# A change to a kernel

A Trainium2 kernel in raw Bass. Each change is traced through the code before it is run; then its result is given, and at the end why.

## The inputs

From the reference program:

~~~python
D_MODEL = 1024
BATCH = 1
SEQ = 256
DEPTH = 2
GRID_W = 64
CTX_LEN = 256
N_MIXERS = 2
N_HEADS = 16
HEAD_DIM = D_MODEL // N_HEADS
NA_KH = 8
NA_KW = 16
NA_QCB = NA_KW
NA_KCB = 2 * NA_KW
WA_KV_HEADS = 4
WA_GROUPS = N_HEADS // WA_KV_HEADS
WA_WINDOW = 128
WA_BLOCK = 128
D_FF = 2816
FFN_RES = 0.5
ROPE_BASE = 10000.0
N_MOD = 9
ALPHA = (2 * DEPTH) ** 0.25
BETA = (8 * DEPTH) ** -0.25
LN_EPS = 1e-5
NEG_INF = -1e30
N_NA_LAYERS = (DEPTH + 1) // 2
N_WA_LAYERS = DEPTH // 2
EPS = 1e-6
FFN_DIM = 1408
Q_BLOCK = 128
SB_HEADS = 4
SB_HEAD_DIM = 64
SB_WIDTH = SB_HEADS * SB_HEAD_DIM
ML_HEADS = 4
ML_HEAD_DIM = 128
ML_WIDTH = ML_HEADS * ML_HEAD_DIM
ML_CHUNK = 128
ML_CONV = 4
ML_FORGET_BIAS_LO = 3.0
ML_FORGET_BIAS_HI = 6.0
MLA_HEADS = 4
MLA_NOPE = 64
MLA_ROPE = 32
MLA_QK = MLA_NOPE + MLA_ROPE
MLA_V = 64
MLA_WIDTH = MLA_HEADS * MLA_V
MLA_Q_RANK = 256
MLA_KV_RANK = 128
ROPE_THETA = 10000.0
N_BRANCH = 3
N_IN = sum(w for _, w in SEGMENTS)
_drawn_inputs = setup_inputs
def setup_inputs(seed=0):
    out = dict(first_inputs(seed))
    for name, value in second_inputs(seed + 1).items():
        if name != "x":
            out[name + "_2"] = value
    return out
def setup_inputs(seed=0):
    import zlib
    import numpy as np
    out = dict(_drawn_inputs(seed))
    spreads = {}
    factors = {'b_mod': 4.81,
     'na_rpb': 8.0,
     'wa_sinks': 8.0,
     'ffn1_norm_2': 4.368,
     'mix_norm_2': 3.165,
     'ml_conv_b_2': 50.69,
     'ml_out_norm_2': 7.252,
     'mla_q_norm_2': 8.0,
     'mla_kv_norm_2': 8.0,
     'mla_q_gain_2': 8.0,
     'mla_k_gain_2': 8.0,
     'ffn2_norm_2': 5.486}
    for name, (base, spread) in spreads.items():
        noise = np.random.default_rng([zlib.crc32(name.encode()), seed]).standard_normal(out[name].shape)
        drawn = base * np.exp(spread * noise) if base else spread * noise
        out[name] = __import__('jax').numpy.asarray(drawn.astype(out[name].dtype))
    for name, factor in factors.items():
        out[name] = (out[name] * factor).astype(out[name].dtype)
    return out
~~~

## The kernel

This version passes the check below. Parts that the changes do not touch are left out, as marked.

~~~python
from contextlib import ExitStack
import numpy as np
import concourse.bass as bass
from concourse import mybir
P = 128
D = 1024
KC = D // P
S = 256
T2 = 2 * S
FF = 2816
HALF = FF // 2
FC = HALF // P
FF2 = 1408
NH = 16
HD = 64
GRID_W = 64
# ... lines 17 to 22 left out
START_CHUNKS = 2 * KC
ALPHA = 4 ** 0.25
ML_H, SB_H, MLA_H = 4, 4, 4
QK = 96
# ... lines 27 to 37 left out
    def up(self, label=None):
        self.n += 1
        if label is not None:
            self.book[(self.name, label)] = self.n
        return self.sem, 1
    def here(self):
        return self.sem, self.n
    def at(self, *label):
        label = label[0] if len(label) == 1 else label
        if (self.name, label) not in self.book:
            self.book.setdefault("missing", set()).add((self.name, label))
        return self.sem, self.book.get((self.name, label), 1)
def columns(*widths):
    at, out = 0, {}
# ... lines 52 to 72 left out
        at, n = cols[name]
# ... lines 74 to 151 left out
def build(nc, A, book):
# ... lines 153 to 156 left out
    def sb(name, shape, dt=F32, scope=ctx):
        return scope.enter_context(nc.sbuf_tensor(name, shape, dt))
# ... lines 159 to 169 left out
    scaled = sb("scaled", [P, 2, T2])
    full_u = sb("full_u", [P, 2, T2])
    rstd = sb("rstd", [P, T2])
# ... lines 173 to 197 left out
    u2hi = sb("u2hi", [P, KC, S], F32R, scope=block2)
    u2lo = sb("u2lo", [P, KC, S], F32R, scope=block2)
# ... lines 200 to 242 left out
        at, n = cols[name]
        return table[:, at:at + n]
    def vec2(l, name, k=0, n=1):
        at = VEC2[name][0] + k
        return v2[:, l, at:at + n]
# ... lines 248 to 259 left out
    block2_loaded = sem("block2_inputs_loaded")
# ... lines 261 to 264 left out
    PE_, ACT_, DVE_, POOL_ = tally("pe_step"), tally("act_step"), tally("dve_step"), tally("pool_step")
    N_INPUTS, N_BLOCK2 = 4, 4
    def plus(x, k, it):
        return x if it is None else x + k * it
# ... lines 269 to 276 left out
    def split_hi(act, u, it=None, early=False):
        if u >= n_units or (it is None and u in split_early and not early):
# ... lines 279 to 283 left out
    def split_lo(dve, u, it=None, early=False):
        if u >= n_units or (it is None and u in split_early and not early):
# ... lines 286 to 288 left out
        dve.tensor_tensor(wlo[u % 2][:, 0:n], raw[u % 2][:, 0:n], whi[u % 2][:, 0:n].bitcast(F32),
                          ALU.subtract).then_inc(lo_done, 1)
# ... lines 291 to 309 left out
    def feature_major(pe, u, half, chunks, x_hi, x_lo, T, out=None, arrived=None):
        out = banks[:, bank(u, half), 0:T] if out is None else out
        for n, k in enumerate(chunks):
            if arrived is not None:
                pe.wait_ge(*arrived(k))
            w_hi, w_lo = cols(whi, u, k, half * P, half * P + P), cols(wlo, u, k, half * P, half * P + P)
            pe.matmul(out, w_hi, x_hi[:, k, 0:T], start=(n == 0), stop=False)
            pe.matmul(out, w_hi, x_lo[:, k, 0:T], start=False, stop=False)
            mm = pe.matmul(out, w_lo, x_hi[:, k, 0:T], start=False, stop=(n == len(chunks) - 1))
        return mm
    def first_unit(pe, ph, s, x_hi, x_lo, T):
        u = ph.u0
        start_unit(pe, u)
        for k in range(KC):
            pe.wait_ge(*DVE_.at("u", s, k))
            for v in (u,):
                for half in range(2):
                    out = banks[:, bank(v, half), 0:T]
                    w_hi, w_lo = (cols(t, v, k, half * P, half * P + P) for t in (whi, wlo))
                    pe.matmul(out, w_hi, x_hi[:, k, 0:T], start=(k == 0), stop=False)
                    pe.matmul(out, w_hi, x_lo[:, k, 0:T], start=False, stop=False)
                    mm = pe.matmul(out, w_lo, x_hi[:, k, 0:T], start=False, stop=(k == KC - 1))
                    if k == KC - 1:
                        mm.then_inc(product, 1)
    def token_major(pe, u, out, tile, a, b, x_hi, x_lo):
        ts = slice(tile * P, tile * P + P)
        for k in range(KC):
            pe.matmul(out, x_hi[:, k, ts], cols(whi, u, k, a, b), start=(k == 0), stop=False)
            pe.matmul(out, x_hi[:, k, ts], cols(wlo, u, k, a, b), start=False, stop=False)
            mm = pe.matmul(out, x_lo[:, k, ts], cols(whi, u, k, a, b), start=False, stop=(k == KC - 1))
# ... lines 340 to 356 left out
    def mod_products(dve, n, it=None, source=None, ready=None):
        source = mod_slot[:, n % 2] if source is None else source
        ready = (mod_landed[n % 2], plus(16 * ((n - START_CHUNKS) // 2 + 1), 32, it)) if ready is None else ready
        dve.wait_ge(*ready)
        flat_mods = mods[:].rearrange("p l m v -> p (l m v)")
        junk = squares[:].rearrange("p a b -> p (a b)")
        for v in range(2):
            if n or v:
                dve.wait_ge(mod_done, plus(2 * n + v, 8, it))
            dve.scalar_tensor_tensor(junk, source, 1.0, crow[:, v], ALU.mult, ALU.mult,
                                     accum_out=flat_mods[:, bass.ds(2 * n + v + 8 * it, 1)] if it is not None
# ... lines 368 to 385 left out
    def vectors_dve(dve, chunks, *parts):
# ... lines 387 to 389 left out
        at = VEC1["b_mod"][0]
        bias = v1[:, at + first:at + last].rearrange("p (m o) -> p m o", o=1)
        dve.wait_ge(mod_done, 2 * last)
        for v in range(2):
            dve.tensor_tensor(mv[:, :, v:v + 1], mv[:, :, v:v + 1], bias, ALU.add).then_inc(*DVE_.up())
        dve.wait_ge(*DVE_.here())
        for what, s in zip(parts[0::2], parts[1::2]):
            l, j = s // 3, s % 3
            for v in range(2):
                s1, s0 = vS1[:, s, :, v], vS0[:, s, :, v]
                g, b = (v1[:, a + KC * (s - 1):a + KC * s] for a in (ag, ab)) if s else (None, None)
                if s == 6:
                    dve.tensor_copy(s1, g).then_inc(*DVE_.up())
                    dve.tensor_copy(s0, b).then_inc(*DVE_.up())
                    continue
                shift, scale, gated_by = (mods[:, l, (3 * j + m) * KC:(3 * j + m + 1) * KC, v] for m in range(3))
                if what == "gate":
                    dve.tensor_scalar(vG[:, s, :, v], gated_by, 1.0 if j == 1 else 0.5, None, ALU.mult)\
                        .then_inc(*DVE_.up())
                    continue
                dve.tensor_scalar(s1, scale, 1.0, None, ALU.add).then_inc(*DVE_.up())
                dve.wait_ge(*DVE_.here())
                if s == 0:
                    dve.tensor_copy(s0, shift).then_inc(*DVE_.up(("shift", v)))
                    continue
                dve.tensor_tensor(s0, b, s1, ALU.mult).then_inc(*DVE_.up())
                dve.wait_ge(*DVE_.here())
                dve.tensor_tensor(s0, s0, shift, ALU.add).then_inc(*DVE_.up())
# ... lines 418 to 435 left out
    def squares_act(act, s, T, source, ccs):
        for cc in ccs:
            act.wait_ge(*source(cc))
            if cc >= 2:
                act.wait_ge(*POOL_.at("sq sum", s, cc - 2))
            act.activation(squares[:, cc % 2, 0:T], h[:, cc, 0:T], ACT.Square).then_inc(*ACT_.up(("sq", s, cc)))
    def sums_pool(pool, s, T, source, mean):
        for cc in range(KC - 2):
            if mean:
                pool.wait_ge(*source(cc))
                if cc == 0:
                    pool.tensor_copy(sums[:, 0, 0:T], h[:, 0, 0:T]).then_inc(*POOL_.up(("sum", s, cc)))
                else:
                    pool.wait_ge(*POOL_.at("sum", s, cc - 1))
                    pool.tensor_tensor(sums[:, 0, 0:T], sums[:, 0, 0:T], h[:, cc, 0:T], ALU.add)\
                        .then_inc(*POOL_.up(("sum", s, cc)))
            pool.wait_ge(*ACT_.at("sq", s, cc))
            if cc == 0:
                pool.tensor_copy(sums[:, 1, 0:T], squares[:, 0, 0:T]).then_inc(*POOL_.up(("sq sum", s, cc)))
            else:
                pool.wait_ge(*POOL_.at("sq sum", s, cc - 1))
                pool.tensor_tensor(sums[:, 1, 0:T], sums[:, 1, 0:T], squares[:, cc % 2, 0:T], ALU.add)\
                    .then_inc(*POOL_.up(("sq sum", s, cc)))
    def means_pe(pe, s, T, source):
        def means(bank_, parts):
            for n, (ready, x) in enumerate(parts):
                pe.wait_ge(*ready)
# ... lines 463 to 465 left out
        if source is not None:
            means(4, [(POOL_.at("sum", s, KC - 3), sums[:, 0, 0:T])] + [(source(cc), h[:, cc, 0:T]) for cc in last])
        means(5, [(POOL_.at("sq sum", s, KC - 3), sums[:, 1, 0:T])]
              + [(ACT_.at("sq", s, cc), squares[:, cc % 2, 0:T]) for cc in last]).then_inc(*PE_.up(("means", s)))
    TAKES = {s: ph for s, ph in zip([x for x in range(6)] + list(range(7, 13)), after_norm)}
    def rstd_act(act, s, T, mean):
        if s in TAKES:
            split_hi(act, TAKES[s].u0 + 1, early=True)
        act.wait_ge(*PE_.at("means", s))
        if mean:
            act.activation(var[:, 0:T], banks[:, 4, 0:T], ACT.Square).then_inc(*ACT_.up(("mean2", s)))
            act.wait_ge(*DVE_.at("var", s))
            act.activation(var[:, 0:T], var[:, 0:T], ACT.Ln, bias=c("ln_eps")).then_inc(*ACT_.up())
        else:
            act.activation(var[:, 0:T], banks[:, 5, 0:T], ACT.Ln, bias=c("rms_eps")).then_inc(*ACT_.up())
        act.wait_ge(*ACT_.here())
        act.activation(rstd[:, 0:T], var[:, 0:T], ACT.Exp, scale=-0.5).then_inc(*ACT_.up(("rstd", s)))
    def centre_dve(dve, s, T):
        dve.wait_ge(*ACT_.at("mean2", s))
        dve.tensor_tensor(var[:, 0:T], banks[:, 5, 0:T], var[:, 0:T], ALU.subtract).then_inc(*DVE_.up())
        dve.wait_ge(*DVE_.here())
        dve.tensor_scalar(var[:, 0:T], var[:, 0:T], 0.0, None, ALU.max).then_inc(*DVE_.up(("var", s)))
        for cc in range(KC // 2):
            centre_chunk(dve, s, T, cc)
    def centre_chunk(dve, s, T, cc):
        dve.tensor_tensor(h[:, cc, 0:T], h[:, cc, 0:T], banks[:, 4, 0:T], ALU.subtract)\
            .then_inc(*DVE_.up(("centred", s, cc)))
    def layer_input_act(act, s, T, ready, scale, shift, x_hi, src=None):
# ... lines 494 to 534 stand in the diff
            else:
                pool.tensor_scalar(h[:, cc, 0:T], h[:, cc, 0:T], gA[:, s - 1, cc:cc + 1],
                                   bA[:, s - 1, cc:cc + 1], ALU.mult, ALU.add).then_inc(*POOL_.up(("h", s, cc)))
    def last_evicted(ph):
        return lambda cc: (evicted, ph.u0 + cc // 2 + 1)
    def scale1(s):
        return lambda cc, kind: vS1[:, s, cc, kind:kind + 1]
    def shift1(s):
        return lambda cc, kind: vS0[:, s, cc, kind:kind + 1]
    def norm1_dve(dve, s, T):
        if s in TAKES:
            split_lo(dve, TAKES[s].u0 + 1, early=True)
        centre_dve(dve, s, T)
        dve.wait_ge(*ACT_.at("rstd", s))
        for cc in range(KC + 1):
            if cc < KC:
                dve.wait_ge(*DVE_.at("centred", s, cc))
                dve.tensor_tensor(h[:, cc, 0:T], h[:, cc, 0:T], rstd[:, 0:T], ALU.mult)\
                    .then_inc(*DVE_.up(("n", s, cc)))
            if cc < KC // 2:
                centre_chunk(dve, s, T, cc + KC // 2)
            if cc and s < 6:
                low_dve(dve, s, T, cc - 1, uhi, ulo)
    def norm1_act(act, s, T):
        rstd_act(act, s, T, True)
        if s < 6:
            layer_input_act(act, s, T, lambda cc: DVE_.at("n", s, cc), scale1(s), shift1(s), uhi)
            return
        for cc in range(KC):
# ... lines 564 to 585 stand in the diff
            seen[name] = at
            at += ph.n
    WIDE = dict(hi=fhi, lo=flo, a=silu_a, full=hidden)
    NARROW = dict(hi=f2hi, lo=f2lo, a=silu_a2, full=hidden2)
    def ffn_in_pe(pe, name, s, T, x_hi, x_lo):
        ph = phases[name]
        def one(u, i, it):
            if ph in after_norm and u == ph.u0:
                first_unit(pe, ph, s, x_hi, x_lo, T)
                return
            start_unit(pe, u, it)
            for half in range(2):
                feature_major(pe, u, half, range(KC), x_hi, x_lo, T).then_inc(product, 1)
        sweep(pe, ph, one)
    def ffn_in_act(act, name, T, buf):
        ph = phases[name]
        def one(u, i, it):
            f = seen[name] + u - ph.u0
            split_hi(act, u + 1, it)
            act.wait_ge(product, plus(2 * u + 1, 4, it))
            if u >= 2:
# ... lines 607 to 609 left out
            act.copy(buf["hi"][:, i, 0:T], buf["full"][:, u % 2, 0:T]).then_inc(f_hi, 1)
        sweep(act, ph, one)
    def ffn_in_dve(dve, name, T, buf):
        ph = phases[name]
        def one(u, i, it):
# ... lines 615 to 620 left out
            dve.tensor_tensor(buf["full"][:, u % 2, 0:T], buf["a"][:, u % 2, 0:T], banks[:, bank(u, 1), 0:T],
                              ALU.mult).then_inc(evicted, 1)
            dve.wait_ge(f_hi, plus(f + 1, 2, it))
            dve.tensor_tensor(buf["lo"][:, i, 0:T], buf["full"][:, u % 2, 0:T],
                              buf["hi"][:, i, 0:T].bitcast(F32), ALU.subtract).then_inc(f_split, 1)
            if it is not None and name in MOD_FIRST:
# ... lines 627 to 630 left out
    def ffn_out_pe(pe, name, T, buf):
        ph, before = phases[name], seen[name.replace("out", "in")]
        for i in range(ph.n):
            start_unit(pe, ph.u0 + i)
            for half in range(2):
                feature_major(pe, ph.u0 + i, half, range(FC), buf["hi"], buf["lo"], T,
                              arrived=(lambda k: (f_split, before + k + 1)) if i + half == 0 else None)\
                    .then_inc(product, 1)
    def out_pe(pe, name, T, x_hi, x_lo, arrived):
        ph = phases[name]
        for i in range(ph.n):
            start_unit(pe, ph.u0 + i)
            for half in range(2):
                feature_major(pe, ph.u0 + i, half, range(KC), x_hi, x_lo, T,
                              arrived=arrived if i + half == 0 else None).then_inc(product, 1)
    def out_act(act, name, s=None, T=None):
        ph = phases[name]
        for i in range(ph.n):
            split_hi(act, ph.u0 + i + 1)
            if s is not None:
                squares_act(act, s, T, last_evicted(ph), (2 * i, 2 * i + 1))
    def out_dve(dve, name, T, gated_by, ready):
        ph = phases[name]
        for i in range(ph.n):
            u = ph.u0 + i
            split_lo(dve, u + 1)
            for half in range(2):
                cc = 2 * i + half
                dve.wait_ge(product, 2 * u + half + 1)
                if ready is not None:
                    dve.wait_ge(*ready(cc))
                for kind, a, b in kinds(T):
                    ins = dve.scalar_tensor_tensor(h[:, cc, a:b], banks[:, bank(u, half), a:b], gated_by(cc, kind),
                                                   h[:, cc, a:b], ALU.mult, ALU.add)
            ins.then_inc(evicted, 1)
# ... lines 666 to 668 left out
    def gate1(s):
        return lambda cc, kind: vG[:, s, cc, kind:kind + 1]
    def block1_ffn(engine, e, tag, s, T):
        after = dict(s=s + 1, T=T)
# ... lines 673 to 681 left out
        if engine == "dve":
            for half in range(2):
                ffn_in_dve(e, f"{tag}.in{half}", T, WIDE)
                out_dve(e, f"{tag}.out{half}", T, gate1(s),
                        last_evicted(phases[f"{tag}.out0"]) if half else lambda cc: POOL_.at("h", s, cc))
# ... lines 687 to 729 left out
    def attention_act(act, tag, tiles, y_hi):
        N = len(tiles)
        for n in range(N + 3):
            if n < N:
# ... lines 734 to 737 left out
                act.activation(probs(n)[:, 0:t["n"]], banks[:, score_bank(n), 0:t["n"]], ACT.Exp,
                               bias=small[:, n % 4:n % 4 + 1], accum_out=small[:, 4 + n % 4:5 + n % 4])\
                    .then_inc(*ACT_.up((tag, "exp", n)))
                if t["sink"] is not None:
                    act.activation(small[:, 8 + n % 4:9 + n % 4], t["sink"], ACT.Exp, bias=small[:, n % 4:n % 4 + 1])\
# ... lines 743 to 756 left out
    def attention_dve(dve, tag, tiles, y_hi, y_lo):
        N = len(tiles)
        for n in range(N + 4):
            if n < N:
# ... lines 761 to 764 left out
                if t["added"] is None:
                    dve.tensor_reduce(nmax, sc, AX.X, ALU.max, negate=True).then_inc(*DVE_.up((tag, "max", n)))
                else:
                    if t["added ready"] is not None:
                        dve.wait_ge(*t["added ready"])
                    w = t["added"].shape[-1]
                    part = sc[:, 0:w]
                    floor = NEG if t["sink"] is None else t["sink"]
                    if t["scale"] == 1.0:
                        dve.tensor_tensor_reduce(part, part, t["added"], 1.0, floor, ALU.add, ALU.max, nmax)\
                            .then_inc(*DVE_.up((tag, "added", n)))
                    else:
                        dve.scalar_tensor_tensor(part, part, t["scale"], t["added"], ALU.mult, ALU.add)\
# ... lines 778 to 786 left out
            if 1 <= n <= N:
# ... lines 788 to 791 left out
                if t["sink"] is not None:
                    dve.wait_ge(*ACT_.at(tag, "sink", m))
                    dve.tensor_tensor(total, total, small[:, 8 + m % 4:9 + m % 4], ALU.add).then_inc(*DVE_.up())
# ... lines 795 to 799 left out
            if n >= 4 and tiles[n - 4]["last"]:
# ... lines 801 to 803 left out
                dve.tensor_tensor(y_lo[:, t["chunk"], 0:w], banks[:, 6 + t["group"] % 2, 0:w],
                                  y_hi[:, t["chunk"], 0:w].bitcast(F32), ALU.subtract)\
                    .then_inc(*DVE_.up((tag, "out", t["group"])))
    def na_tiles():
        tiles = []
        for hd in range(NH):
            ck, p0 = hd // 2, HD * (hd % 2)
            for t in range(4):
                k0 = 0 if t < 2 else S
                tiles.append(dict(
                    q=qT[p0:p0 + HD, ck, t * P:(t + 1) * P], k=kT[p0:p0 + HD, ck, k0:T2], n=T2 - k0,
                    added=na_bias[:, hd % 2, t * S:(t + 1) * S] if t < 2 else None, scale=1.0,
# ... lines 816 to 818 left out
                tiles[-1]["added ready"] = POOL_.at("bias", hd) if t == 0 else None
# ... lines 820 to 848 left out
        for what, T in (("q", Tq), ("k", T2)):
# ... lines 850 to 867 left out
    def qkv_act(act, tag, Tq):
        for what, T, dst, scale in (("q", Tq, qT, HD ** -0.5), ("k", T2, kT, 1.0)):
            ph = phases[f"{tag}.{what}"]
            for i in range(ph.n):
                u = ph.u0 + i
                split_hi(act, u + 1)
                for half in range(2):
                    act.wait_ge(product, 2 * u + half + 1)
                    ins = act.activation(dst[:, 2 * i + half, 0:T], banks[:, bank(u, half), 0:T], ACT.Copy, scale=scale)
                ins.then_inc(evicted, 1)
        ph = phases[f"{tag}.v"]
        for i in range(ph.n):
            u = ph.u0 + i
            split_hi(act, u + 1)
            for half in range(2):
                act.wait_ge(product, 2 * u + half + 1)
                ins = act.copy(vv[:, 2 * half:2 * half + 2, i * 256:(i + 1) * 256],
                               banks[:, bank(u, half), :].rearrange("p (t n) -> p t n", t=2))
            ins.then_inc(evicted, 1)
# ... lines 887 to 899 left out
    def wa_rope_pe(pe):
        for j in range(10):
            src = qT[:, j, 0:S] if j < KC else kT[:, j - KC, 0:S]
# ... lines 903 to 907 left out
    def wa_rope_dve(dve):
        qkv_done(dve, "L1")
        dve.wait_ge(window_loaded, 16)
        for j in range(10):
# ... lines 912 to 917 left out
            dve.tensor_tensor(x, x, t, ALU.add).then_inc(*DVE_.up(("rotated", j)))
    def bias_pool(pool):
        pool.wait_ge(mod_done, 2 * (MOD_FIRST["L0.v"] + KC))
        for hd in range(NH + 1):
# ... lines 922 to 925 left out
            if hd >= 1:
                m = hd - 1
                pool.wait_ge(bias_loaded[m % 2], 16 * (m // 2 + 1))
                bias = na_bias[:, m % 2, :].rearrange("p (r c) -> p r c", c=GRID_W)
                mask = c("na_mask").rearrange("p (o c) -> p o c", o=1).to_broadcast([P, T2 // GRID_W, GRID_W])
                pool.tensor_tensor(bias, bias, mask, ALU.add)\
                    .then_inc(*POOL_.up(("bias", m)))
# ... lines 933 to 950 left out
    def z_act(act, l):
        ph = phases[f"M{l}.z"]
        for i in range(ph.n):
# ... lines 954 to 959 left out
            for half in range(2):
                ps = banks[:, bank(u, half), 0:S]
                act.wait_ge(product, 2 * u + half + 1)
                if i == 0:
                    act.wait_ge(*DVE_.at("sbq bias"))
                    ins = act.activation(sbq[:, half], ps, ACT.Identity, scale=HD ** -0.5, bias=vec2(l, "b_sbq", half))
                elif i == 1:
                    ins = act.activation(sbk[:, half], ps, ACT.Identity, bias=vec2(l, "b_sbk", half))
                elif i < 7:
                    cc = 2 * (i - 3) + half
                    ins = act.activation(conv_in[:, cc, 3:], ps, ACT.Identity, bias=vec2(l, "b_mlqk", cc))
                elif i < 11:
                    cc = 2 * (i - 9) + half
                    ins = act.activation(osig[:, cc], ps, ACT.Sigmoid, bias=vec2(l, "b_mlo", cc))
                elif i == 11:
                    ins = act.activation(cq[:, half], ps, ACT.Identity, bias=vec2(l, "b_cq", half))
                elif half == 0:
                    ins = act.activation(cq[:, 2], ps, ACT.Identity, bias=vec2(l, "b_ckv"))
                else:
                    ins = act.activation(kr[HD:QK, :], banks[HD:QK, bank(u, 1), 0:S], ACT.Identity,
                                         bias=vec2(l, "b_kr")[HD:QK])
            if i < 12:
                ins.then_inc(evicted, 1)
            else:
                ins.then_inc(*ACT_.up(("kr", l)))
    def conv_dve(dve, l, tap):
        for cc in range(KC):
            x, w = conv_in[:, cc, tap:tap + S], vec2(l, "conv_w", 8 * tap + cc)
            if tap == 0:
                dve.wait_ge(*POOL_.at("conv pad", l))
# ... lines 990 to 997 left out
    def z_dve(dve, l):
        ph = phases[f"M{l}.z"]
        for i in range(ph.n):
# ... lines 1001 to 1004 left out
            if i in (2, 7, 8):
                for tile in range(2):
# ... lines 1007 to 1009 left out
                    ins = dve.tensor_tensor(dst, banks[:, bank(u, tile), 0:256], rows2[:, l, at:at + 256], ALU.add)
                ins.then_inc(evicted, 1)
            if 8 <= i < 12:
                conv_dve(dve, l, i - 8)
            if i == 12:
                dve.wait_ge(*ACT_.at("kr", l))
                at = ROW2["b_if"][0]
                for tile in range(2):
                    ins = dve.tensor_tensor(iff[:, tile], banks[:, bank(u, 1), 256 + 8 * tile:264 + 8 * tile],
                                            rows2[:, l, at:at + 8], ALU.add)
                ins.then_inc(evicted, 1)
# ... lines 1021 to 1059 left out
    def sb_act(act, l):
# ... lines 1061 to 1066 left out
        for r in range(2):
            e = sb_bufs(r)[2]
            act.wait_ge(*ACT_.at("sb abs", l, r))
            act.activation(e, e, ACT.Exp, scale=-1.0).then_inc(*ACT_.up(("sb e", l, r)))
        for r in range(2):
            e = sb_bufs(r)[2]
            act.wait_ge(*ACT_.at("sb e", l, r))
            act.activation(e, e, ACT.Ln, bias=c("one")).then_inc(*ACT_.up(("sb ln", l, r)))
# ... lines 1075 to 1081 left out
    def sb_dve(dve, l):
        mask = c("sb_mask")
        for r in range(2):
            z, later, e, keep, zl, w = sb_bufs(r)
            dve.wait_ge(*ACT_.at("sb ln", l, r))
            dve.scalar_tensor_tensor(keep, z, 0.0, e, ALU.max, ALU.add).then_inc(*DVE_.up())
            dve.wait_ge(*DVE_.here())
            dve.tensor_tensor(zl, z, keep, ALU.subtract).then_inc(*DVE_.up())
# ... lines 1090 to 1093 left out
        for r in range(2):
            z, later, e, keep, zl, w = sb_bufs(r)
            dve.wait_ge(*PE_.at("sb later", l, r))
            dve.tensor_tensor(zl, later, zl, ALU.add).then_inc(*DVE_.up(("sb logw", l, r)))
# ... lines 1098 to 1108 left out
    LF, CUM, FTOT, R_, M_, RMAX, NEGM, EXPARG, EXPS, DEN, RDEN, SS, MNEW, ABS = 0, 1, 2, 3, 4, 5, 6, 7, 9, 11, 13, 14, 15, 16
# ... lines 1110 to 1162 left out
    def ml_act(act, l):
# ... lines 1164 to 1168 left out
        act.activation(ab, ab, ACT.Exp, scale=-1.0).then_inc(*ACT_.up())
        act.wait_ge(*ACT_.here())
        act.activation(ab, ab, ACT.Ln, bias=c("one")).then_inc(*ACT_.up(("ml ln", l)))
# ... lines 1172 to 1182 left out
        for hd in range(4):
            act.activation(full_u[:, 0, hd * P:(hd + 1) * P], banks[:, 0, hd * P:(hd + 1) * P], ACT.Copy,
                           scale=slot(EXPS)[:, hd:hd + 1]).then_inc(*ACT_.up(("ml k end", l)))
        act.wait_ge(*DVE_.at("ml m masked", l))
        for j in range(8):
            w = flat(w_buf)[:, j * P:(j + 1) * P]
            act.activation(w, w, ACT.Exp, bias=slot(R_)[:, j:j + 1]).then_inc(*ACT_.up(("ml w", l)))
        act.wait_ge(*PE_.at("ml state", l))
        act.copy(full_u[:, 1, :], banks[:, 1, :]).then_inc(*ACT_.up())
        act.copy(slot(ABS)[:, 0:4], banks[:, 2, 0:4]).then_inc(*ACT_.up(("ml state", l)))
        act.wait_ge(*DVE_.at("ml ss", l))
        act.activation(slot(SS), slot(SS), ACT.Ln, scale=1 / 128, bias=c("rms_eps")).then_inc(*ACT_.up())
        act.wait_ge(*ACT_.here())
        act.activation(slot(SS), slot(SS), ACT.Exp, scale=-0.5).then_inc(*ACT_.up(("ml rms", l)))
        for hd in range(4):
            act.wait_ge(*DVE_.at("ml y", l, hd))
            act.copy(yhi[:, 2 + hd, :], flat(w_buf)[:, hd * S:(hd + 1) * S]).then_inc(*ACT_.up(("ml y hi", l, hd)))
    def ml_dve(dve, l):
        tt, up = dve.tensor_tensor, DVE_.up
# ... lines 1202 to 1207 left out
        tt(tc(slot(R_)), iff[:, :, 0:4], tc(slot(CUM)), ALU.subtract).then_inc(*up())
# ... lines 1209 to 1217 left out
        for j in range(8):
            tt(wb[:, j], rows[:, j], causal, ALU.add).then_inc(*up())
# ... lines 1220 to 1228 left out
        tt(args[:, 0:4], slot(FTOT)[:, 0:4], slot(MNEW)[:, 0:4], ALU.subtract).then_inc(*up())
        dve.wait_ge(*DVE_.here())
        tt(args[:, 0:4], args[:, 0:4], slot(R_)[:, 0:4], ALU.add).then_inc(*up())
        tt(args[:, 4:8], slot(MNEW)[:, 0:4], slot(M_)[:, 4:8], ALU.subtract).then_inc(*up())
# ... lines 1233 to 1240 left out
        for j in range(8):
            tt(wb[:, j], rows[:, j], c("causal_t"), ALU.add).then_inc(*up(("ml m masked", l)))
# ... lines 1243 to 1254 left out
        for hd in range(4):
            dve.scalar_tensor_tensor(nb[:, 4 + hd], banks[:, 3, hd * P:(hd + 1) * P], w_inter[:, hd:hd + 1],
                                     nb[:, 4 + hd], ALU.mult, ALU.add).then_inc(*up())
# ... lines 1258 to 1260 left out
        tt(den[:, 4:8], den[:, 4:8], den[:, 8:12], ALU.add).then_inc(*up())
# ... lines 1262 to 1275 left out
        dve.tensor_reduce(slot(SS), wb, AX.X, ALU.add).then_inc(*up(("ml ss", l)))
# ... lines 1277 to 1280 left out
        for hd in range(5):
# ... lines 1282 to 1285 left out
            if hd:
                g = hd - 1
                dve.wait_ge(*ACT_.at("ml y hi", l, g))
# ... lines 1289 to 1322 left out
    def mla_act(act, l):
# ... lines 1324 to 1326 left out
        act.activation(var[:], banks[:, 0, :], ACT.Ln, bias=c("rms_eps")).then_inc(*ACT_.up())
        act.wait_ge(*ACT_.here())
        act.activation(rstd[:], var[:], ACT.Exp, scale=-0.5).then_inc(*ACT_.up(("mla rms", l)))
# ... lines 1330 to 1335 left out
        act.wait_ge(*POOL_.at("mla kr", l))
# ... lines 1337 to 1340 left out
        act.activation(rot, ms, ACT.Ln, bias=c("rms_eps")[0:QK]).then_inc(*ACT_.up())
        act.wait_ge(*ACT_.here())
        act.activation(rot, rot, ACT.Exp, scale=-0.5).then_inc(*ACT_.up(("mla head rms", l)))
        attention_act(act, f"M{l}", mla_tiles(), yhi)
    def mla_dve(dve, l):
        up = DVE_.up
# ... lines 1347 to 1365 left out
        dve.tensor_tensor(qk[0:QK], qk[0:QK], rot, ALU.add).then_inc(*up(("mla rotated", l)))
        attention_dve(dve, f"M{l}", mla_tiles(), yhi, ylo)
    def mix_pool(pool, l):
        ph = phases[f"M{l}.ffn0.out0"]
        pool.wait_ge(evicted, ph.u0 + ph.n)
        pool.memset(conv_in[:, :, 0:3], 0.0).then_inc(*POOL_.up(("conv pad", l)))
        z_done(pool, l)
        pool.wait_ge(*ACT_.at("kr", l))
        for hd in range(4):
            pool.wait_ge(*POOL_.here())
            pool.tensor_copy(qk[HD:QK, 4 + hd, :], kr[HD:QK, :]).then_inc(*POOL_.up(("mla kr", l)))
    def rope_tables_dve(dve):
        ang, turns, red = sums[0:QK, 0, 0:S], sums[0:QK, 1, 0:S], (squares[0:QK, 0, 0:S], squares[0:QK, 1, 0:S])
        up, TURN, MAGIC = DVE_.up, 2 * np.pi, float(1.5 * 2 ** 23)
# ... lines 1380 to 1382 left out
        dve.wait_ge(block2_loaded, 16 * N_BLOCK2)
# ... lines 1384 to 1387 left out
        for j, quarter in enumerate((0.0, 0.25)):
            r = red[j]
            dve.tensor_scalar(turns, ang, float(1 / TURN), quarter, ALU.mult, ALU.add).then_inc(*up())
            dve.wait_ge(*DVE_.here())
            dve.tensor_scalar(turns, turns, MAGIC, None, ALU.add).then_inc(*up())
            dve.wait_ge(*DVE_.here())
            dve.tensor_scalar(turns, turns, MAGIC, None, ALU.subtract).then_inc(*up())
            dve.wait_ge(*DVE_.here())
            dve.scalar_tensor_tensor(r, turns, -first, ang, ALU.mult, ALU.add).then_inc(*up())
            for x in (second, third):
                dve.wait_ge(*DVE_.here())
                dve.scalar_tensor_tensor(r, turns, -x, r, ALU.mult, ALU.add).then_inc(*up())
            dve.wait_ge(*DVE_.here())
            dve.tensor_scalar(r, r, float(quarter * TURN), 3.1415925, ALU.add, ALU.min).then_inc(*up())
            dve.wait_ge(*DVE_.here())
            dve.tensor_scalar(r, r, -3.1415925, None, ALU.max).then_inc(*up("reduced"))
        for l in range(2):
            b = vec2(l, "b_sbq", 0, 2)
            dve.tensor_scalar(b, b, HD ** -0.5, None, ALU.mult).then_inc(*up("sbq bias"))
# ... lines 1407 to 1415 left out
    def merge_pe(pe, l):
# ... lines 1417 to 1421 left out
        def one(u, j, it):
            start_unit(pe, u, it, per=4)
            for half in range(2):
                if j < 3:
                    feature_major(pe, u, half, range(KC), u2hi, u2lo, S).then_inc(product, 1)
                    continue
# ... lines 1428 to 1437 left out
    def merge_act(act, l):
        def one(u, j, it):
            split_hi_merge(act, u + 1, it)
            if j == 3:
                for half in range(2):
                    act.wait_ge(merged_full, 16 * l + 2 * half + 2 + 4 * it)
                    ins = act.copy(mhi[:, 2 * it + half, :], gated[:, half, 0, :])
                    ins.then_inc(merged_hi, 1)
# ... lines 1446 to 1448 left out
            for half in range(2):
                act.wait_ge(product, 2 * u + half + 1 + 8 * it)
                at = VEC2["b_gates"][0] + 8 * j + half
                ins = act.activation(gate[:, 2 * j + half, :], banks[:, bank(u, half), 0:S], ACT.Sigmoid,
                                     bias=v2[:, l, bass.ds(at + 2 * it, 1)])
            ins.then_inc(evicted, 1)
# ... lines 1455 to 1459 left out
    def merge_dve(dve, l):
        def one(u, j, it):
            dve.wait_ge(hi_done, u + 2 + 4 * it)
            v = (u + 1) % 2
            dve.tensor_tensor(wlo[v][:, 0:KC * 256], raw[v][:, 0:KC * 256], whi[v][:, 0:KC * 256].bitcast(F32),
                              ALU.subtract).then_inc(lo_done, 1)
# ... lines 1466 to 1468 left out
            for half in range(2):
                dve.wait_ge(product, 2 * u + half + 1 + 8 * it)
                for b in range(3):
                    src = banks[:, bank(u, half), b * S:(b + 1) * S] if b < 2 else banks[:, 4 + half, 0:S]
                    ins = dve.tensor_tensor(gated[:, half, b, :], gate[:, 2 * b + half, :], src, ALU.mult)
                    if b < 2 or half == 0:
                        ins.then_inc(gated_done, 1)
                    else:
                        ins.then_inc(evicted, 1)
            for half in range(2):
                dve.wait_ge(merged_hi, 8 * l + half + 1 + 2 * it)
                dve.tensor_tensor(mlo[:, 2 * it + half, :], gated[:, half, 0, :],
                                  mhi[:, 2 * it + half, :].bitcast(F32), ALU.subtract).then_inc(merged_lo, 1)
        merge_loop(dve, l, one)
    def merge_pool(pool, l):
        pool.wait_ge(*POOL_.here())
        u = phases[f"M{l}.merge"].u0 + 3
        with pool.Fori(0, 4) as it:
            for half in range(2):
# ... lines 1488 to 1491 left out
                pool.tensor_tensor(gated[:, half, 0, :], gated[:, half, 0, :], gated[:, half, 1, :], ALU.add)\
                    .then_inc(merged_full, 1)
                pool.wait_ge(merged_full, 16 * l + 2 * half + 1 + 4 * it)
                pool.tensor_tensor(gated[:, half, 0, :], gated[:, half, 0, :], gated[:, half, 2, :], ALU.add)\
# ... lines 1496 to 1498 left out
    def _(sp):
# ... lines 1500 to 1504 left out
        for name, ph in phases.items():
            if name in ("M0.z", "M1.z"):
# ... lines 1507 to 1511 left out
                continue
# ... lines 1513 to 1517 left out
    def _(pe):
# ... lines 1519 to 1533 left out
        for l in range(2):
            s = 7 + 3 * l
            means_pe(pe, s, S, None)
            ffn_in_pe(pe, f"M{l}.ffn0.in0", s, S, u2hi, u2lo)
# ... lines 1538 to 1546 left out
            ffn_in_pe(pe, f"M{l}.ffn1.in0", s + 2, S, u2hi, u2lo)
            ffn_out_pe(pe, f"M{l}.ffn1.out0", S, NARROW)
    @block.scalar
    def _(act):
        start_act(act)
        act.wait_ge(*DVE_.at("shift", 1))
        layer_input_act(act, 0, T2, None, scale1(0), shift1(0), uhi)
# ... lines 1554 to 1570 left out
        for dst, src in ((k2, "const2"), (v2, "vec2"), (rows2, "rows2"), (positions, "positions")):
            act.dma_start(dst[:], A[src]).then_inc(block2_loaded, 16)
        squares_act(act, 7, S, lambda cc: ACT_.at("h", 6, cc), range(KC))
        for l in range(2):
            s = 7 + 3 * l
            if l == 0:
                act.wait_ge(block2_loaded, 16 * N_BLOCK2)
            norm2_act(act, s, l, "ffn1_norm", u2hi)
            ffn_in_act(act, f"M{l}.ffn0.in0", S, NARROW)
            out_act(act, f"M{l}.ffn0.out0", s + 1, S)
            norm2_act(act, s + 1, l, "mix_norm", u2hi)
# ... lines 1582 to 1589 left out
            norm2_act(act, s + 2, l, "ffn2_norm", u2hi)
# ... lines 1591 to 1593 left out
    def _(dve):
        mod_start_dve(dve)
        split_lo(dve, 0)
        split_lo(dve, 1, early=True)
        for cc in range(KC):
            low_dve(dve, 0, T2, cc, uhi, ulo)
        block1_ffn("dve", dve, "L0.ffn0", 0, T2)
        norm1_dve(dve, 1, T2)
        qkv_dve(dve, "L0")
        attention_dve(dve, "L0", na_tiles(), uhi, ulo)
        out_dve(dve, "L0.wo", T2, gate1(1), lambda cc: POOL_.at("h", 1, cc))
        norm1_dve(dve, 2, T2)
        block1_ffn("dve", dve, "L0.ffn1", 2, T2)
        norm1_dve(dve, 3, T2)
        block1_ffn("dve", dve, "L1.ffn0", 3, T2)
        norm1_dve(dve, 4, T2)
        qkv_dve(dve, "L1")
        wa_rope_dve(dve)
        attention_dve(dve, "L1", wa_tiles(), uhi, ulo)
        out_dve(dve, "L1.wo", S, gate1(4), lambda cc: POOL_.at("h", 4, cc))
        norm1_dve(dve, 5, S)
        block1_ffn("dve", dve, "L1.ffn1", 5, S)
# ... lines 1616 to 1626 stand in the diff
            sb_dve(dve, l)
            ml_dve(dve, l)
# ... lines 1629 to 1669 stand in the diff
def units(w, chunks=None):
    w = np.asarray(w)
    K, N = w.shape[-2:]
    w = w.reshape(-1, K // P, P, N // 256, 256)
    return np.ascontiguousarray(w.transpose(0, 3, 2, 1, 4)).reshape(-1, P, K // P * 256)
def by_partition(v):
    v = np.asarray(v)
    return v.reshape(-1, P).T
def lay_out(a):
    n = {k: np.asarray(v) for k, v in a.items()}
    c1, cw, c2 = const_arrays()
    out = {"const1": c1, "const_wa": cw, "const2": c2}
    tokens = np.concatenate([n["x"][0], n["ctx"][0]], 0)
    out["x"] = tokens.reshape(T2, KC, P).transpose(2, 1, 0)
    out["crow"] = np.broadcast_to(np.stack([n["c"][0], n["c_ctx"]]), (P, 2, D))
    out["vec1"] = np.concatenate([by_partition(n[k]) for k in ("b_mod", "ln_g", "ln_b")], 1)
    out["wa_sinks"] = np.broadcast_to(n["wa_sinks"], (P, NH))
    out["w_mod"] = n["w_mod"].transpose(0, 2, 1).reshape(MOD_CHUNKS, P, D)
    def ffn_in(w, hidden):
        w = w.reshape(-1, D, 2, hidden // P, P).transpose(0, 1, 3, 2, 4).reshape(-1, D, 2 * hidden)
# ... lines 1690 to 1736 left out
    out["vec2"] = np.stack(vec, 1)
# ... lines 1738 to 1743 left out
def kernel(**inputs):
# ... lines 1745 to 1748 left out
    for _ in range(2):
        nc = bacc.Bacc("TRN2", target_bir_lowering=False, num_devices=1)
        A, arrays = {}, {}
        for name, a in laid.items():
            arrays[f"in_{name}"] = a
            A[name] = nc.dram_tensor(f"in_{name}", a.shape, mybir.dt.from_np(a.dtype), kind="ExternalInput").ap()
        A["out"] = nc.dram_tensor("out", (P, KC, S), F32, kind="ExternalOutput").ap()
# ... lines 1756 to 1760 left out
~~~

## The check

Each version is built for the chip and then run in the instruction-level simulator with its race detector on. The run must end, and the outputs must be finite and agree with the reference within bounds. A version can fail by a data race, a semaphore race, a deadlock, NaN or inf, wrong values, a read of memory that it has not written, or a refusal by the build. The simulator fills memory that was never written with NaN and refuses most reads of bytes that still belong to an earlier tile. The race detector takes semaphore waits and drains, with what follows from them, as order. Queue order serves between TensorE's matmuls and transposes, except in the row-tile case below; on another engine it does not order a compute instruction's write after an earlier compute instruction's read, whatever the distance. It also counts as data races, when nothing orders them, two engines on one PSUM bank and 32-partition quadrant, reads included; two matmuls from different row tiles of one tiling mode into one bank and quadrant; and two Pool instructions in which different Q7 cores both read or both write the same 16 partitions, the cores being counted from each operand's start partition. A wait on an engine's compute instruction covers its earlier compute instructions. Most reads of SBUF or PSUM bytes last written under another tensor's name are refused, padding included.

## Change 1, to the kernel above

~~~diff
--- before.py
+++ after.py
@@ -494,41 +494,32 @@
         for cc in range(KC):
             if ready is not None:
                 act.wait_ge(*ready(cc))
-            x = h[:, cc] if src is None else src[:, cc % 2]
+            x = h[:, cc] if src is None else src(cc)
             for kind, a, b in kinds(T):
                 args = dict(scale=scale(cc, kind)) | ({} if shift is None else dict(bias=shift(cc, kind)))
                 act.activation(x_hi[:, cc, a:b], x[:, a:b], ACT.Identity, **args)\
                     .then_inc(*ACT_.up(("u hi", s, cc)))
-    def full_pool(pool, s, T, ready, scale, shift, src=None):
-        for cc in range(KC):
-            pool.wait_ge(*ready(cc))
+            if shift is None:
+                continue
             if cc >= 2:
-                pool.wait_ge(*DVE_.at("u", s, cc - 2))
-            x = h[:, cc] if src is None else src[:, cc % 2]
+                act.wait_ge(*DVE_.at("u", s, cc - 2))
             for kind, a, b in kinds(T):
-                if shift is None:
-                    ins = pool.tensor_scalar(full_u[:, cc % 2, a:b], x[:, a:b], scale(cc, kind), None, ALU.mult)
-                else:
-                    ins = pool.tensor_scalar(full_u[:, cc % 2, a:b], x[:, a:b], scale(cc, kind), shift(cc, kind),
-                                             ALU.mult, ALU.add)
-            ins.then_inc(*POOL_.up(("full", s, cc)))
-    def full1_pool(pool, s, T, T_residual=None):
-        ready = (lambda cc: DVE_.at("shift", 1)) if s == 0 else (lambda cc: DVE_.at("n", s, cc))
-        full_pool(pool, s, T, ready, scale1(s), shift1(s))
-        residual_pool(pool, s, T_residual or T)
-    def full2_pool(pool, s, l, name):
-        if l == 0:
-            pool.wait_ge(block2_loaded, 16 * N_BLOCK2)
-        full_pool(pool, s, S, lambda cc: DVE_.at("n", s, cc), lambda cc, kind: vec2(l, name, cc), None, src=scaled)
+                act.activation(full_u[:, cc % 2, a:b], x[:, a:b], ACT.Identity, scale=scale(cc, kind),
+                               bias=shift(cc, kind)).then_inc(*ACT_.up(("full", s, cc)))
     def low_dve(dve, s, T, cc, x_hi, x_lo):
-        dve.wait_ge(*ACT_.at("u hi", s, cc))
-        dve.wait_ge(*POOL_.at("full", s, cc))
+        dve.wait_ge(*ACT_.at("full", s, cc))
         dve.tensor_tensor(x_lo[:, cc, 0:T], full_u[:, cc % 2, 0:T], x_hi[:, cc, 0:T].bitcast(F32),
                           ALU.subtract).then_inc(*DVE_.up(("u", s, cc)))
+    def normed(cc):
+        return (scaled, full_u)[cc // 2 % 2][:, cc % 2]
+    def low2_dve(dve, s, l, name, cc, x_hi, x_lo):
+        dve.wait_ge(*ACT_.at("u hi", s, cc))
+        dve.scalar_tensor_tensor(x_lo[:, cc, 0:S], normed(cc)[:, 0:S], vec2(l, name, cc),
+                                 x_hi[:, cc, 0:S].bitcast(F32), ALU.mult, ALU.subtract)\
+            .then_inc(*DVE_.up(("u", s, cc)))
     def residual_pool(pool, s, T):
-        pool.wait_ge(*POOL_.at("full", s, KC - 1))
         for cc in range(KC):
-            pool.wait_ge(*ACT_.at("u hi", s, cc))
+            pool.wait_ge(*ACT_.at("full", s, cc))
             if s == 0:
                 pool.tensor_scalar(h[:, cc, 0:T], h[:, cc, 0:T], ALPHA, None, ALU.mult)\
                     .then_inc(*POOL_.up(("h", s, cc)))
@@ -564,22 +555,21 @@
             act.wait_ge(*DVE_.at("n", s, cc))
             act.activation(h[:, cc, 0:T], h[:, cc, 0:T], ACT.Identity, scale=vS1[:, s, cc, 0:1],
                            bias=vS0[:, s, cc, 0:1]).then_inc(*ACT_.up(("h", s, cc)))
-    def norm2_dve(dve, s, x_hi, x_lo):
+    def norm2_dve(dve, s, l, name, x_hi, x_lo):
         split_lo(dve, TAKES[s].u0 + 1, early=True)
         dve.wait_ge(*ACT_.at("rstd", s))
         for cc in range(KC + 1):
             if cc < KC:
-                if cc >= 2:
-                    dve.wait_ge(*ACT_.at("u hi", s, cc - 2))
-                    dve.wait_ge(*POOL_.at("full", s, cc - 2))
-                dve.tensor_tensor(scaled[:, cc % 2, 0:S], h[:, cc, 0:S], rstd[:, 0:S], ALU.mult)\
+                if cc >= 4:
+                    dve.wait_ge(*DVE_.at("u", s, cc - 4))
+                dve.tensor_tensor(normed(cc)[:, 0:S], h[:, cc, 0:S], rstd[:, 0:S], ALU.mult)\
                     .then_inc(*DVE_.up(("n", s, cc)))
             if cc:
-                low_dve(dve, s, S, cc - 1, x_hi, x_lo)
+                low2_dve(dve, s, l, name, cc - 1, x_hi, x_lo)
     def norm2_act(act, s, l, name, x_hi):
         rstd_act(act, s, S, False)
         layer_input_act(act, s, S, lambda cc: DVE_.at("n", s, cc), lambda cc, kind: vec2(l, name, cc), None,
-                        x_hi, src=scaled)
+                        x_hi, src=normed)
     seen, at = {}, 0
     for name, ph in phases.items():
         if ".in" in name:
@@ -1616,11 +1606,11 @@
         norm1_dve(dve, 6, S)
         for l in range(2):
             s = 7 + 3 * l
-            norm2_dve(dve, s, u2hi, u2lo)
+            norm2_dve(dve, s, l, "ffn1_norm", u2hi, u2lo)
             half_gate = lambda cc, kind: 0.5
             ffn_in_dve(dve, f"M{l}.ffn0.in0", S, NARROW)
             out_dve(dve, f"M{l}.ffn0.out0", S, half_gate, None)
-            norm2_dve(dve, s + 1, u2hi, u2lo)
+            norm2_dve(dve, s + 1, l, "mix_norm", u2hi, u2lo)
             if l == 0:
                 rope_tables_dve(dve)
             z_dve(dve, l)
@@ -1629,41 +1619,38 @@
             mla_dve(dve, l)
             merge_dve(dve, l)
             out_dve(dve, f"M{l}.wo", S, lambda cc, kind: 1.0, None)
-            norm2_dve(dve, s + 2, u2hi, u2lo)
+            norm2_dve(dve, s + 2, l, "ffn2_norm", u2hi, u2lo)
             ffn_in_dve(dve, f"M{l}.ffn1.in0", S, NARROW)
             out_dve(dve, f"M{l}.ffn1.out0", S, half_gate, None)
     @block.gpsimd
     def _(pool):
         for n in range(START_CHUNKS):
             start_load(pool, n)
-        full1_pool(pool, 0, T2)
+        residual_pool(pool, 0, T2)
         block1_ffn("pool", pool, "L0.ffn0", 0, T2)
-        full1_pool(pool, 1, T2)
+        residual_pool(pool, 1, T2)
         for what in "qkv":
             mod_loads(pool, f"L0.{what}")
         bias_pool(pool)
         sums_pool(pool, 2, T2, last_evicted(phases["L0.wo"]), True)
-        full1_pool(pool, 2, T2)
+        residual_pool(pool, 2, T2)
         block1_ffn("pool", pool, "L0.ffn1", 2, T2)
-        full1_pool(pool, 3, T2)
+        residual_pool(pool, 3, T2)
         block1_ffn("pool", pool, "L1.ffn0", 3, T2)
         pool.wait_ge(mod_done, 2 * MOD_CHUNKS)
         pool.dma_start(window_tables, A["const_wa"]).then_inc(window_loaded, 16)
-        full1_pool(pool, 4, T2, S)
+        residual_pool(pool, 4, S)
         sums_pool(pool, 5, S, last_evicted(phases["L1.wo"]), True)
-        full1_pool(pool, 5, S)
+        residual_pool(pool, 5, S)
         block1_ffn("pool", pool, "L1.ffn1", 5, S)
         for l in range(2):
             s = 7 + 3 * l
             if l == 0:
                 sums_pool(pool, s, S, None, False)
-            full2_pool(pool, s, l, "ffn1_norm")
             sums_pool(pool, s + 1, S, None, False)
-            full2_pool(pool, s + 1, l, "mix_norm")
             mix_pool(pool, l)
             merge_pool(pool, l)
             sums_pool(pool, s + 2, S, None, False)
-            full2_pool(pool, s + 2, l, "ffn2_norm")
             if l == 0:
                 sums_pool(pool, s + 3, S, None, False)
     ctx.close()
~~~

### Trace

1. The hunks in order.
- `layer_input_act`: `src` becomes a callable. For layers with a shift, ACT now also writes `full_u[:, cc % 2]` after waiting for `u` of cc-2, and marks ("full", s, cc) on the ACT tally.
- `full_pool`, `full1_pool`, `full2_pool` are gone. `low_dve` waits on ACT's `full` only.
- `normed(cc)`: four slots, two in `scaled` and two in `full_u`. `low2_dve` is new: one `scalar_tensor_tensor` into `x_lo`.
- `residual_pool` waits per chunk for ACT `full`.
- `norm2_dve` takes `l, name`, writes `normed(cc)`, and waits for `u` of cc-4. `norm2_act` passes `src=normed`.
- The DVE and Pool bodies follow. Pool keeps `residual_pool`, `sums_pool`, `mix_pool` and `merge_pool` among these.

2. Block 1, values and legality. ACT computes `Identity` with `scale=scale(cc, kind)` and `bias=shift(cc, kind)`. The Trainium skill's ScalarE page gives `func(scale * in + bias)` with scale and bias as immediates or per-partition pointers. `full_u` is F32 in SBUF, so the operand is legal. `x_hi` comes from the same affine, and `x_lo` is the difference from its rounded form. Values close.

3. Block 1, loop by hand for s=1, T=512. DVE: n0, centre 4, then at cc=1 n1, centre 5, low 0.
- low 0 waits `full` 0; ACT produces that after n0, with no `u` wait because cc < 2.
- At cc=2 ACT waits `u` 0, which low 0 raises. DVE meanwhile needs only `full` 1 for low 1.
- At cc=7 ACT waits n7 and `u` 5. DVE has done low 6 by cc=7, and low 7 is issued at cc=8.
No cycle arises. Each label is overwritten by the second kind's increment, so `full` names the last of the token ranges, and waiting on it covers both.

4. Is `x_hi` still ordered before `low_dve`, whose `u hi` wait was dropped? ACT issues `u hi` of chunk cc before `full` of cc on the same tally. A wait on an engine's compute instruction covers its earlier compute instructions. Closed.

5. `full_u` reuse on ACT. Within a layer, `act.wait_ge(*DVE_.at("u", s, cc - 2))` precedes the overwrite, and that `u` waited on the earlier `full`. At the start of a layer, slot 0 had been read by `u` (s-1, 6); ACT first waits n(s, 0), and DVE reaches that only after PE products that depended on every `u` of the previous layer. Ordered by waits, not by distance.

6. The special case s=0. `ready` is None, but ACT waits ("shift", 1), after which DVE runs `split_lo(dve, 0)`, `split_lo(dve, 1, early=True)` and then `low_dve`. ACT at cc=2 now waits `u` (0, 0). Could DVE be stuck in `split_lo` waiting for an ACT `split_hi` that comes after `layer_input_act`? For unit 1, `ffn_in_act` skips the early split, so an explicit call stands in a part left out: `start_act` or the lines after `layer_input_act`. If it stood after, ACT and DVE would wait on each other. In the printed order of every other layer `rstd_act` makes its early `split_hi` before the layer's input, and `start_act` is the only call before this one. The deciding line is left out; nothing printed shows a cycle.

7. `residual_pool`. It overwrites `h[:, cc]` after ACT `full` of cc. The readers of that chunk are ACT `u hi` and `full`, both covered; DVE's write n(cc) precedes ACT's read through `ready`. `low_dve` does not read `h`. For s=4, `residual_pool(pool, 4, S)` writes 256 columns while `full` covers all 512. `gA` and `bA` were reached through DVE n before; now through ACT `full`, which waited n. For s=0 the load of `h` is covered through the same ACT reads. Closed.

8. `normed`: cc 0,1 in `scaled`; 2,3 in `full_u`; 4,5 in `scaled`; 6,7 in `full_u`. Thus cc and cc-4 share a slot. `dve.wait_ge(*DVE_.at("u", s, cc - 4))` orders DVE's own read, and that `low2_dve` had waited `u hi` of cc-4, so ACT's read is covered as well. DVE at cc=4 has already issued low2 0, 1 and 2, so the wait is met.

9. `low2_dve` ordering and operands. It reads `normed(cc)`, written by DVE itself. The wait on `u hi` closes this, since ACT waited n(cc). The operation is (n × weight) − `x_hi`, the former product and subtraction, with `vec2(l, name, cc)` as a [P, 1] scalar. Both SBUF tensors start at partition 0, so the VectorE page's two-quadrant hazard does not apply. The output is F32R, as in `low_dve`.

10. Is `v2` loaded before DVE reads it at s=7, now that Pool's `block2_loaded` wait is gone? ACT executes `act.wait_ge(block2_loaded, 16 * N_BLOCK2)` before `norm2_act`, and DVE waits `u hi`. That carries the order.

11. First writes of `full_u` by DVE at cc=2,3 of a norm have no slot wait. For s=7 the earlier readers include DVE `u` (5, 6..7), with PE products and DVE's product waits in between. For s=8 the earlier readers are `u` and `u hi` of 7; PE waits `u`, and DVE waits its product. Between s=8 and s=9 ACT writes `full_u` in `ml_act`; the visible state copies are followed by DVE's wait on "kr"-independent mLSTM results. Correction: "kr" plays no part there; the order into s=9 comes from mixer output, merge and `wo` products, which DVE waits on before `norm2_dve(s + 2)`. Conversely, ACT's `full_u` writes in `ml_act` follow its u hi reads through `u`, PE and the `product` waits of `z_act`.

12. Pool without `full2_pool`. `sums_pool(s + 1)` overwrites `sums[:, 1]`, which PE reads in means(s). Its first copy waits ACT sq(s+1, 0). ACT issues that in `out_act`, after `rstd_act` waited `PE_.at("means", s)`. Ordered. `sums_pool(9)` likewise follows ACT sq(9, 0), after `wo` eviction and so after `rope_tables_dve` used `sums` and `squares`. `sums_pool(10)` follows ACT sq(10, 0), after means(9).

13. `mix_pool` now starts sooner. Its memset of `conv_in` still has `pool.wait_ge(evicted, ph.u0 + ph.n)`, which at l=1 puts it after the l=0 convolution. Its `qk` copies keep `z_done` and the "kr" wait. `merge_pool` keeps its own waits. No DVE or ACT line printed still asks for a Pool "full" mark.

14. Weighing. No fault was found in the printed lines. The riskiest new access is DVE's write of `normed(cc)` into `full_u`, closed within a norm by the `u` wait of cc-4 plus `u hi`, and across norms by PE products. The remaining risk is the hidden place of ACT's first early split, which would make a deadlock at s=0. The forecast is a pass.

Verdict before the run: it passes the check (chance of passing: 83 in 100).

### Result

The version passed the check.

## Why change 1 passed

A near version failed with a data race:

~~~text
RaceCondition: Single-core race (core 0)
WRITE(scaled) without proper synchronization with prior op READ(scaled) which is DVE instruction #1543, but this WRITE is only synchronized with DVE instructions through #1541.
[cut]
~~~

From that version to this one:

~~~diff
--- before.py
+++ after.py
@@ -495,5 +495,5 @@
             if ready is not None:
                 act.wait_ge(*ready(cc))
-            x = h[:, cc] if src is None else src[:, cc % 2]
+            x = h[:, cc] if src is None else src(cc)
             for kind, a, b in kinds(T):
                 args = dict(scale=scale(cc, kind)) | ({} if shift is None else dict(bias=shift(cc, kind)))
@@ -511,7 +511,9 @@
         dve.tensor_tensor(x_lo[:, cc, 0:T], full_u[:, cc % 2, 0:T], x_hi[:, cc, 0:T].bitcast(F32),
                           ALU.subtract).then_inc(*DVE_.up(("u", s, cc)))
+    def normed(cc):
+        return (scaled, full_u)[cc // 2 % 2][:, cc % 2]
     def low2_dve(dve, s, l, name, cc, x_hi, x_lo):
         dve.wait_ge(*ACT_.at("u hi", s, cc))
-        dve.scalar_tensor_tensor(x_lo[:, cc, 0:S], scaled[:, cc % 2, 0:S], vec2(l, name, cc),
+        dve.scalar_tensor_tensor(x_lo[:, cc, 0:S], normed(cc)[:, 0:S], vec2(l, name, cc),
                                  x_hi[:, cc, 0:S].bitcast(F32), ALU.mult, ALU.subtract)\
             .then_inc(*DVE_.up(("u", s, cc)))
@@ -559,5 +561,7 @@
         for cc in range(KC + 1):
             if cc < KC:
-                dve.tensor_tensor(scaled[:, cc % 2, 0:S], h[:, cc, 0:S], rstd[:, 0:S], ALU.mult)\
+                if cc >= 4:
+                    dve.wait_ge(*DVE_.at("u", s, cc - 4))
+                dve.tensor_tensor(normed(cc)[:, 0:S], h[:, cc, 0:S], rstd[:, 0:S], ALU.mult)\
                     .then_inc(*DVE_.up(("n", s, cc)))
             if cc:
@@ -566,5 +570,5 @@
         rstd_act(act, s, S, False)
         layer_input_act(act, s, S, lambda cc: DVE_.at("n", s, cc), lambda cc, kind: vec2(l, name, cc), None,
-                        x_hi, src=scaled)
+                        x_hi, src=normed)
     seen, at = {}, 0
     for name, ph in phases.items():
~~~

The tightest spot is the reuse of a normalised slot in `norm2_dve`. Change 1 makes DVE itself a reader of that slot, through `low2_dve`; before, `low_dve` read `full_u` and `x_hi` but not that slot, and the slot was guarded by the ACT `u hi` and Pool `full` waits for cc-2.

With two slots and no wait of its own, DVE runs n0, n1, low 0, n2. Low 0 reads `scaled` slot 0 and n2 overwrites it. The last wait before n2 is low 0's `u hi` 0, which carries order back to n0 but not to low 0 itself.

The message says the same: the read is #1543, the write is synchronized only through #1541. It names no chunk; n2 after low 0 is the likely pair.

The passing version has four slots from `normed(cc)`, and `dve.wait_ge(*DVE_.at("u", s, cc - 4))` precedes the overwrite. At cc=4 low 0, 1 and 2 are already issued, so the wait can be met, and it covers ACT's read too, since `u` 0 waited `u hi` 0.

The deciding rule is the check's: queue order on DVE does not order a write after an earlier read.

On a chip. No chip run of this version is shown, and a pass in the simulator leaves that open.

The trace in hindsight. The forecast was right. Step 8 decided it: it quoted the cc-4 wait, paired it with the slot shared by cc and cc-4, and found low 0, 1 and 2 issued before cc=4. Step 9 completed it with the `u hi` wait. The "kr" remark in step 11 was withdrawn there. Step 6 rested on left-out lines, and the pass settles that doubt for the simulator: no deadlock at s=0. Step 11's order across the mixer rested partly on left-out reads of `full_u`; the run reported no race there.

To carry over. When an instruction is moved so that one non-TensorE engine both reads and rewrites a rotating slot, look for a semaphore wait on that read before the rewrite, and check that the awaited read is issued earlier in the same queue.
